# A change to a kernel

A Trainium2 kernel in Tile. Each change is traced through the code before it is run; then its result is given, and at the end why.

## The inputs

From the reference program:

~~~python
D_MODEL = 2048
BATCH = 1
SEQ = 512
DEPTH = 1
CTX_LEN = 256
GRID_W = 64
N_DIR = 2
D_MIX = D_MODEL
SSD_WIDTH = D_MIX // 2
GDN_WIDTH = D_MIX - SSD_WIDTH
SSD_HEAD_DIM = 64
SSD_HEADS = SSD_WIDTH // SSD_HEAD_DIM
SSD_GROUPS = 2
SSD_HEADS_PER_GROUP = SSD_HEADS // SSD_GROUPS
SSD_STATE = 128
SSD_CONV_DIM = SSD_WIDTH + 2 * SSD_GROUPS * SSD_STATE
GDN_HEAD_DIM = 128
GDN_HEADS = GDN_WIDTH // GDN_HEAD_DIM
GDN_CONV_DIM = 3 * GDN_WIDTH
CONV_K = 5
CHUNK = 128
EPS = 1e-6
OFF_XBC = D_MIX
OFF_DT = OFF_XBC + SSD_CONV_DIM
OFF_QKV = OFF_DT + N_DIR * SSD_HEADS
OFF_BETA = OFF_QKV + GDN_CONV_DIM
OFF_ALPHA = OFF_BETA + N_DIR * GDN_HEADS
IN_DIM = OFF_ALPHA + N_DIR * GDN_HEADS
DEPTH_2 = 2
PLE_DIM = 256
N_EVEN = (DEPTH_2 + 1) // 2
N_ODD = DEPTH_2 // 2
CHUNK_2 = 64
CONV_W = 4
A_DK = 128
A_WIDTH = D_MODEL // 2
A_HEADS = A_WIDTH // A_DK
A_DV = A_WIDTH // A_HEADS
A_QK = A_HEADS * A_DK
B_WIDTH = D_MODEL // 2
B_BLOCK = 128
B_BLOCKS = B_WIDTH // B_BLOCK
LRU_C = 8.0
def setup_inputs(seed=0):
    out = dict(first_inputs(seed))
    for name, value in second_inputs(seed + 1).items():
        if name != "x":
            out[name + "_2"] = value
    return out
def setup_inputs(seed=0):
    import zlib
    import numpy as np
    out = dict(_drawn_inputs(seed))
    spreads = {}
    factors = {'ctx': 3.457,
     'c_ctx': 4.806,
     'b_ada': 4.068,
     'post_norm_w': 3.183,
     'conv_ssd_b': 6.318,
     'ssd_d': 4.496,
     'ssd_norm_w': 3.596,
     'gdn_norm_w': 6.105,
     'e_norm_2': 4.794,
     'a_lb_logits_2': 8.0,
     'a_norm_2': 8.0,
     'b_conv_b_2': 3.45,
     'b_b_r_2': 8.0,
     'b_b_i_2': 5.551,
     'o_norm_2': 6.565,
     'c_conv_b_2': 200.0,
     'c_b_i_2': 64.0,
     'c_norm_2': 30.631,
     'ple_norm_2': 39.088,
     'final_norm_2': 20.534}
    for name, (base, spread) in spreads.items():
        noise = np.random.default_rng([zlib.crc32(name.encode()), seed]).standard_normal(out[name].shape)
        drawn = base * np.exp(spread * noise) if base else spread * noise
        out[name] = jnp.asarray(drawn.astype(out[name].dtype))
    for name, factor in factors.items():
        out[name] = (out[name] * factor).astype(out[name].dtype)
    return out
~~~

## The kernel

This version passes the check below. Parts that the changes do not touch are left out, as marked.

~~~python
# ... lines 1 to 3 stand in the diff
from concourse import mybir
from concourse.masks import make_identity
F32 = mybir.dt.float32
F32R = mybir.dt.float32r
AF = mybir.ActivationFunctionType
ALU = mybir.AluOpType
PSUM = bass.MemoryType.PSUM
# ... lines 11 to 17 stand in the diff
def _blocks(w, ncol=P):
    k, m = w.shape
    return np.ascontiguousarray(w.reshape(k // P, P, m // ncol, ncol).transpose(2, 1, 0, 3))
def layout(I):
    vec, off = [], {}
# ... lines 23 to 32 left out
    put("pre", I["pre_norm_w"][0])
    put("post", I["post_norm_w"][0])
    for j in range(5):
        put(f"cs{j}", I["conv_ssd_w"][0, j])
# ... lines 37 to 59 left out
    A = {"vec": np.ascontiguousarray(np.concatenate(vec, axis=1))}
    f32 = np.float32
    sc = np.zeros((96, 4), f32)
# ... lines 63 to 71 left out
    oc = np.zeros((64, 1), f32)
# ... lines 73 to 75 left out
    A["drow"] = np.ascontiguousarray(np.repeat(I["ssd_d"][0], 64)[None])
    A["crow"] = np.ascontiguousarray(I["c"])
    A["xT"] = np.ascontiguousarray(I["x"][0].T).reshape(16, P, 512)
    A["ctxT"] = np.ascontiguousarray(I["ctx"][0].T).reshape(16, P, 256)
    A["pT"] = np.ascontiguousarray(I["p_2"][:, 0].transpose(0, 2, 1)).reshape(2, 2, P, 512)
    wa = I["w_ada"][0]
    A["wada"] = np.ascontiguousarray(
        wa[:, :4096].reshape(16, P, 2, 16, P).transpose(3, 1, 0, 2, 4)).reshape(16, P, 16, 256)
    A["wgate"] = np.ascontiguousarray(wa[:, 4096:].T).reshape(16, P, 2048)
    wi = I["w_in"][0]
    small = np.zeros((2048, P), f32)
# ... lines 87 to 100 left out
    osm = np.zeros((2048, 64), f32)
# ... lines 102 to 105 left out
    A["plew"] = np.ascontiguousarray(np.stack([_blocks(I["ple_w_2"][i]) for i in range(2)]))
    A["pgate"] = np.ascontiguousarray(np.stack([_blocks(I["ple_gate_w_2"][i]) for i in range(2)]))
    A["bwr"] = np.ascontiguousarray(I["b_w_r_2"][0])
    A["bwi"] = np.ascontiguousarray(I["b_w_i_2"][0])
    return A, off
class Prog:
# ... lines 112 to 114 left out
    def v(self, name, j=0, n=1):
        o, _ = self.off[name]
# ... lines 117 to 134 left out
    def gemm(self, blocks, kc=16):
        for _ in self.gemm_steps(blocks, kc):
            pass
    def gemm_steps(self, blocks, kc=16):
        nc, wp = self.nc, self.wp
        uses, total = {}, {}
        for b in blocks:
            for _, _, ap, key in b["acts"]:
                total[key] = total.get(key, 0) + 3 * kc
        qk = min(4, kc)
        for q in (self.order if kc == 16 else range(kc // qk)):
            sp = []
            for b in blocks:
                m = b["src"].shape[2]
                with self.tc.high_priority():
                    r = wp.tile([P, qk, m], F32, tag="wr", name="wr", bufs=self.wr_bufs)
                    nc.sync.dma_start(r, b["src"][:, q * qk:(q + 1) * qk, :])
                    hi = wp.tile([P, qk, m], F32R, tag="wh", name="wh", bufs=self.w_bufs)
                    lo = wp.tile([P, qk, m], F32R, tag="wl", name="wl", bufs=self.w_bufs)
# ... lines 154 to 156 left out
            for kk in range(qk):
                k = q * qk + kk
                for b, (hi, lo) in zip(blocks, sp):
# ... lines 160 to 165 left out
                    for w, x, ap, key in seq:
# ... lines 167 to 170 left out
                        yield
        for b in sorted(blocks, key=lambda b: not b.get("first")):
            b["done"](*[a[2] for a in b["acts"]])
    def gemm_tokens(self, src, done):
        nc, wp = self.nc, self.wp
        n = src.shape[2]
        ps = [self.pm.tile([P, 512], F32, tag="mm", name="mm") for _ in range(4)]
        ks = [4 * q + k for q in self.order for k in range(4)]
        for k0 in range(0, 16, 512 // n):
            kn = ks[k0:k0 + 512 // n]
            with self.tc.high_priority():
                r, hi, lo = (wp.tile([P, len(kn), n], dt, tag=t, name=t, bufs=b) for t, dt, b in
                             (("wr", F32, self.wr_bufs), ("wh", F32R, self.w_bufs), ("wl", F32R, self.w_bufs)))
                nc.sync.dma_start(r, src[:, kn[0]:kn[-1] + 1])
                nc.scalar.activation(out=hi, in_=r, func=AF.Copy)
                nc.vector.tensor_tensor(out=lo, in0=r, in1=hi.bitcast(F32), op=SUB)
            for c in range(4):
                t = slice(c * P, (c + 1) * P)
                for i, k in enumerate(kn):
                    first, last = k0 + i == 0, k0 + i == 15
                    nc.tensor.matmul(ps[c][:, :n], self.xh[k][:, t], lo[:, i], start=first, stop=False)
                    nc.tensor.matmul(ps[c][:, :n], self.xl[k][:, t], hi[:, i], start=False, stop=False)
                    nc.tensor.matmul(ps[c][:, :n], self.xh[k][:, t], hi[:, i], start=False, stop=last)
        for c in range(4):
            done(c, ps[c][:, :n])
    def weave(self, steps, n, weight):
        self.steps, self.left, self.weight = steps, n, weight
    def feed(self, w):
        if self.steps is None:
            return
        n = int(self.left * w / max(self.weight, w) + 0.5)
        self.left -= n
# ... lines 203 to 208 stand in the diff
        self.steps = None
    def lat(self, src, hi, lo, done):
        m = src.shape[2]
        ps = self.pm.tile([P, 512], F32, tag="mm", name="mm")
        return dict(src=src, acts=[(hi, lo, ps[:m, :], id(ps))], done=done)
    def sc(self, name="sc"):
        return self.pq.tile([P, 512], F32, tag="sc", name=name)
    def split(self, raw, hi, lo, scale=None):
        nc = self.nc
        if scale is None:
            nc.scalar.activation(out=hi, in_=raw, func=AF.Copy)
            nc.vector.tensor_tensor(out=lo, in0=raw, in1=hi.bitcast(F32), op=SUB)
        else:
            nc.scalar.activation(out=hi, in_=raw, func=AF.Identity, scale=scale)
            nc.vector.scalar_tensor_tensor(out=lo, in0=raw, scalar=scale, in1=hi.bitcast(F32),
                                           op0=MUL, op1=SUB)
    def rsqrt_rows(self, acc, n, out, tmp):
# ... lines 226 to 233 left out
        nc.scalar.activation(out=out, in_=tmp, func=AF.Exp, scale=-0.5)
# ... lines 235 to 244 left out
    def startup(self):
        nc, D = self.nc, self.D
        self.xh, self.xl, self.ch, self.cl = [], [], [], []
        with self.tc.tile_pool(name="st", bufs=2, side="right") as st:
# ... lines 249 to 251 left out
            for i, n in enumerate(("c", "cc")):
                nc.scalar.activation(out=th[:, :, i], in_=self.v(n, 0, 16), func=AF.Tanh, scale=0.5)
# ... lines 254 to 262 left out
            def modulation(k):
                pr = self.sc("pr")
                for q in range(8):
# ... lines 266 to 268 left out
                    wl = st.tile([P, 2, 256], F32R, name="wal", bufs=6)
                    nc.scalar.activation(out=wh, in_=w, func=AF.Copy)
                    (nc.gpsimd if q % 4 == 3 else nc.vector).tensor_tensor(out=wl, in0=w, in1=wh.bitcast(F32), op=SUB)
                    for j in range(2):
                        for i, x in enumerate((wl, wh)):
# ... lines 274 to 285 left out
                nc.vector.tensor_scalar(out=m[:, 1, :], in0=m[:, 1, :], scalar1=1.0,
                                        scalar2=self.v("pre", k), op0=ADD, op1=MUL)
            def square(k):
                for raw, pool, tag, n, src in ((xr, self.ap, "hi", 512, D["xT"]), (cr, self.cx, "chi", 256, D["ctxT"])):
                    raw.append(pool.tile([P, n], F32, tag=tag, name="raw"))
                    nc.sync.dma_start(raw[k], src[k])
# ... lines 292 to 341 left out
    def conv5(self, ps, is_lat, taps, bias, out, th):
# ... lines 343 to 352 left out
        if bias is None:
            nc.scalar.activation(out=out, in_=ps, func=AF.Identity, scale=taps[2])
        else:
            nc.scalar.activation(out=out, in_=ps, func=AF.Identity, scale=taps[2], bias=bias)
# ... lines 357 to 361 left out
    def both(self, src, done, share=None):
        m = src.shape[2]
        ps = self.pm.tile([P, 512], F32, tag="mm", name="mm")
        if share is None:
# ... lines 366 to 368 left out
        return dict(src=src, keep=(ps, pc),
                    acts=[(self.xh, self.xl, ps[:m, :], "l%d" % id(ps)),
                          (self.ch, self.cl, pc[:m, o:o + 256], "c%d" % id(pc))], done=done)
    def conv_block(self, names, j, has_bias, sink):
        taps = [self.h(names + str(i), j) for i in range(5)]
        bias = self.h("cb", j) if has_bias else None
        def done(ps, pc=None):
            outs = []
            for p, n, t in ((pc, 256, "c"), (ps, 512, "l")):
                if p is None:
# ... lines 379 to 386 left out
    def small_done(self, ps, pc):
        nc, b1 = self.nc, self.b1
        with self.tc.tile_pool(name="sm", bufs=1, side="right") as st:
# ... lines 390 to 401 left out
            nc.scalar.activation(out=ax, in_=ax, func=AF.Exp, scale=-1.0)
# ... lines 403 to 407 left out
            nc.scalar.activation(out=ax[32:64], in_=x[32:64], func=AF.Tanh, scale=0.5)
# ... lines 409 to 438 left out
            for src, s1, s2, g0 in ((a, self.AAs, self.AAg, 64), (sp, self.dts, self.beg, 32),
                                    (de, self.DEs, self.DEg, 64), (ea, self.EAs, self.EAg, 64)):
                for c0, c1 in ((0, 4), (4, 6)):
                    q = self.sc("smt")
                    for c in range(c0, c1):
                        nc.tensor.transpose(q[:, (c - c0) * 96:(c - c0 + 1) * 96],
                                            src[:, c * P:(c + 1) * P], self.ident[:96, :96])
# ... lines 446 to 452 left out
    def ssd_pool_tiles(self):
        pass
    def ssd_bc(self, kind, lat, ctx):
        nc, sp = self.nc, self.sp
        if kind == "C":
# ... lines 458 to 466 left out
    def to_tm(self, dst, lat, ctx, eng="act"):
        nc = self.nc
        for src, c0, n in ((ctx, 0, 2), (lat, 2, 4)):
            q = self.sc("ttm")
            self.transposes(q, None, [src[:, i * P:(i + 1) * P] for i in range(n)])
# ... lines 472 to 484 left out
    def ssd_unit(self, u, xt):
# ... lines 486 to 492 left out
        for d in (1, 0):
            order = (1, 0, 5, 4, 3, 2) if d else (0, 1, 2, 3, 4, 5)
            r0 = 16 * d + h0
            H = None
            for i, c in enumerate(order):
# ... lines 498 to 506 left out
                if i < 5:
# ... lines 508 to 513 left out
                    if H is None:
# ... lines 515 to 526 left out
    def ssd_diag(self, u, c, xt, y, yo, e, drow):
# ... lines 528 to 536 left out
        for r in range(4):
# ... lines 538 to 540 left out
            nc.scalar.activation(out=Z[:, r], in_=self.cbL[:, c - 2], func=AF.Copy, scale=self.dts[:, c, b:b + 1])
# ... lines 542 to 558 left out
    def gdn_prep(self, h):
        nc, g = self.nc, self.gp
        v6 = lambda a: a.rearrange("p (c n) -> p c n", n=P)
        kf = g.tile([P, 768], F32, name="kf")
        nc.sync.dma_start(kf, self.kD[h])
# ... lines 564 to 577 left out
        kt = g.tile([P, 6, P], F32, name="kt")
        ss = g.tile([P, 6], F32, name="ss")
        junk = g.tile([P, P], F32, name="junk", bufs=1)
        for c0, n in ((0, 4), (4, 2)):
            q = self.sc("kT")
            self.transposes(q, None, [kf[:, (c0 + i) * P:(c0 + i + 1) * P] for i in range(n)])
            nc.scalar.activation(out=kt[:, c0:c0 + n], in_=v6(q[:, :n * P]), func=AF.Copy)
            for i in range(n):
                nc.scalar.activation(out=junk, in_=q[:, i * P:(i + 1) * P], func=AF.Square,
                                     accum_out=ss[:, c0 + i:c0 + i + 1])
        nc.sync.dma_start(self.ktD[h], kt)
# ... lines 589 to 596 left out
        vt = g.tile([P, 6, P], F32, name="vt")
        for c0, n in ((0, 4), (4, 2)):
            q = self.sc("vT")
            self.transposes(q, None, [vf[:, (c0 + i) * P:(c0 + i + 1) * P] for i in range(n)])
            nc.vector.tensor_tensor(out=vt[:, c0:c0 + n], in0=v6(q[:, :n * P]),
                                    in1=ss[:, c0:c0 + n].unsqueeze(2).to_broadcast([P, n, P]), op=MUL)
        nc.sync.dma_start(self.vtD[h], vt)
        X = g.tile([P, 768], F32, name="X")
        for c0, n in ((0, 4), (4, 2)):
            q = self.sc("kk")
            for i in range(n):
                s = slice((c0 + i) * P, (c0 + i + 1) * P)
                nc.tensor.matmul(q[:, i * P:(i + 1) * P], kf[:, s], kf[:, s], start=True, stop=True)
            nc.vector.tensor_tensor(out=X[:, c0 * P:(c0 + n) * P], in0=q[:, :n * P],
                                    in1=E[:, c0 * P:(c0 + n) * P], op=MUL)
        nc.sync.dma_start(self.XD[h], X)
        Xc = g.tile([P, 6, 32], F32, name="Xc", bufs=1)
        Xv = v6(X)
# ... lines 615 to 646 left out
    def phase_a(self):
# ... lines 648 to 651 left out
        self.kD, self.vD = dt("kD", [8, P, 768]), dt("vD", [8, P, 768])
        self.ED = dt("ED", [8, P, 512])
        self.ktD, self.vtD = dt("ktD", [8, P, 6, P]), dt("vtD", [8, P, 6, P])
# ... lines 655 to 662 left out
        X, B, C = (lambda j: xbc[j]), (lambda g: xbc[8 + g]), (lambda g: xbc[10 + g])
# ... lines 664 to 679 left out
        bx = lambda j, **k: self.both(X(j), cb("cs", j, True, sink_x(j)), **k)
        bB = lambda g, **k: self.both(B(g), cb("cs", 8 + g, True, lambda l, c: self.ssd_bc("B", l, c)), **k)
        def bC(g):
            taps = cb("cs", 10 + g, True, lambda l, c: self.ssd_bc("C", l, c))
            return self.lat(C(g), self.xh, self.xl, lambda ps: taps(ps))
        bk = lambda h: self.both(K(h), cb("cg", 8 + h, False, sink_kv(self.kD, h)))
# ... lines 686 to 690 left out
        self.gemm([bB(0, share=(s0, 0)), bx(0, share=(s0, 256)), bx(1, share=(s1, 0)),
                   dict(self.both(D["w_small"], small, share=(s1, 256)), first=True)])
# ... lines 693 to 712 left out
        self.b2 = tc.alloc_tile_pool(name="b2", bufs=1, side="right")
        with tc.tile_pool(name="gp", bufs=1, side="right") as self.gp:
# ... lines 715 to 723 left out
            self.qf = []
            for h in range(2):
                for _ in self.query(h):
                    pass
            self.gemm([self.lat(D["w_z"][0], self.xh, self.xl, lambda ps: setattr(self, "z0", ps))])
    def query(self, h):
        yield from self.gemm_steps([self.lat(self.D["w_qkv"][h], self.xh, self.xl, lambda ps: self.query_conv(h, ps))])
    def query_conv(self, h, ps):
        o = self.b2.tile([P, 512], F32, name="qf", bufs=2)
# ... lines 733 to 745 stand in the diff
        ZB = g.tile([P, 6, 32], F32, name="ZB")
        WF = g.tile([P, 6, 32], F32, name="WF")
        nc.vector.transpose(out=fl(ZB), in_=fl(WB))
        nc.vector.transpose(out=fl(WF), in_=fl(ZF))
        D = [self.Dg[:, h, d] for d in range(2)]
        R, H = self.R32, self.R64
        W = [g.tile([P, 6, P], F32, name=f"W{d}", bufs=2) for d in range(2)]
        for d in range(2):
            nc.gpsimd.memset(W[d], 0.0)
# ... lines 755 to 778 stand in the diff
        def prod(n, lhs, rhs):
            q = self.sc("mg")
            v = q[:, 0:6 * n].rearrange("p (c n) -> p c n", n=n)
            for c in range(6):
                nc.tensor.matmul(v[:, c], lhs[:, c], rhs[:, c], start=True, stop=True)
            return v
        neg = lambda o, i: nc.vector.tensor_scalar(out=o, in0=i, scalar1=-1.0, scalar2=None, op0=MUL)
# ... lines 786 to 817 stand in the diff
        for d, c in enumerate(cs):
# ... lines 819 to 850 stand in the diff
                nc.vector.scalar_tensor_tensor(out=Sn[d], in0=S[d], scalar=self.ETb[:, 32 + 8 * d + h, c:c + 1],
                                               in1=q[:, 0:P], op0=MUL, op1=ADD)
        return vns, Sn
# ... lines 854 to 863 stand in the diff
        for d in range(2):
            e = self.load(g, f"qe{d}", [P, 512], self.EA[64 + 8 * d + h].partition_broadcast(P))
            nc.vector.tensor_tensor(out=e, in0=e, in1=qf, op=MUL)
            qe.append(e)
        Y = []
# ... lines 869 to 872 left out
        q = self.sc("qk")
        for c in range(4):
            s = slice(c * P, (c + 1) * P)
            nc.tensor.matmul(q[:, s], kf[:, 256 + c * P:384 + c * P], qf[:, s], start=True, stop=True)
# ... lines 877 to 879 left out
        sq = g.tile([P, 512], F32, name="sqq", tag="sqq", bufs=2)
        nc.scalar.activation(out=sq, in_=qf, func=AF.Square)
        q = self.sc("qn")
        for c in range(4):
            nc.tensor.matmul(q[:, c:c + 1], sq[:, c * P:(c + 1) * P], self.ones[:, 0:1], start=True, stop=True)
# ... lines 885 to 896 stand in the diff
                nc.tensor.matmul(q[:, 0:P], Y[d][:, c - 2], vn[d], start=False, stop=True)
                if i < 2:
                    nc.scalar.activation(out=o[:, c - 2], in_=q[:, 0:P], func=AF.Copy)
                else:
# ... lines 901 to 907 stand in the diff
            nc.scalar.activation(out=junk, in_=o[:, c], func=AF.Square, accum_out=ss[:, c:c + 1])
        t = g.tile([P, 4], F32, name="tq")
        nc.vector.tensor_scalar(out=rq, in0=rq, scalar1=float(P) ** -0.5, scalar2=None, op0=MUL)
        nc.vector.tensor_tensor(out=t, in0=rq, in1=rq, op=MUL)
        nc.vector.tensor_tensor(out=ss, in0=ss, in1=t, op=MUL)
        nc.vector.tensor_scalar(out=ss, in0=ss, scalar1=1.0 / P, scalar2=EPS, op0=MUL, op1=ADD)
        nc.gpsimd.tensor_tensor(out=ss, in0=ss, in1=self.mhalf, op=ALU.pow)
# ... lines 915 to 918 left out
    def zgate(self, ps, pool, pin=lambda ins: ins):
        nc = self.nc
        zs = pool.tile([P, 512], F32, name="zs")
        pin(nc.scalar.activation(out=zs, in_=ps, func=AF.Tanh, scale=0.5))
        pin(nc.vector.scalar_tensor_tensor(out=zs, in0=zs, scalar=1.0, in1=ps, op0=ADD, op1=MUL))
        return zs
    def phase_b(self):
        nc, tc, D = self.nc, self.tc, self.D
        self.yF = self.dr.tile([16, P, 512], F32, name="yF")
        with (tc.tile_pool(name="cq", bufs=1) as self.cv, tc.tile_pool(name="gq", bufs=1, side="right", reuse_waits="tile") as g):
            self.gq = g
            self.pads_lat(self.cv)
            c6, big = [P, 6, P], [P, 512]
            for n, shape, bufs in (("kf", [P, 768], 2), ("kt", c6, 2), ("vt", c6, 2), ("t1", [P, 6, 64], 1),
                                   ("yg", big, 4), ("El", big, 1), ("qe0", big, 1), ("qe1", big, 1), ("Yf", big, 1),
                                   ("sqq", big, 2), ("X", c6, 1), ("W0", c6, 2), ("ZF", [P, 6, 32], 1),
                                   ("WB", [P, 6, 32], 1), ("ZB", [P, 6, 32], 1), ("WF", [P, 6, 32], 1)):
                g.tile(shape, F32, name=n, bufs=bufs, **(dict(tag="sqq") if n == "sqq" else {}))
# ... lines 937 to 944 left out
            self.par = g.tile([P, 2], F32, name="par")
            for b in range(4):
                nc.gpsimd.memset(self.par[32 * b:32 * b + 32, 0:1], float(1 - b % 2))
                nc.gpsimd.memset(self.par[32 * b:32 * b + 32, 1:2], float(b % 2))
# ... lines 949 to 953 left out
            def finish(h):
                q = self.sc("oT")
                self.transposes(q, None, [o[h][:, c] for c in range(4)])
                y = g.tile([P, 512], F32, name="yo", tag="sqq", bufs=2)
                nc.vector.scalar_tensor_tensor(out=y, in0=q, scalar=gn, in1=z[h], op0=MUL, op1=MUL)
                nc.sync.dma_start(self.yF[8 + h], y)
            def gate(m, ps):
                t = self.zgate(ps, self.b2)
                if m >= 8:
                    z[m - 8] = t
# ... lines 964 to 971 stand in the diff
                    else:
                        steps = self.gemm_steps([self.lat(D["w_z"][m], self.xh, self.xl, lambda ps: gate(m, ps))])
                    for i, _ in enumerate(steps):
# ... lines 975 to 1011 stand in the diff
        yg = self.load(g, "yg", [P, 512], self.yr[h], bufs=4)
        nc.vector.scalar_tensor_tensor(out=yg, in0=yg, scalar=0.5, in1=z, op0=MUL, op1=MUL)
        self.ygs.append(yg)
        if h % 4 == 0:
# ... lines 1016 to 1021 left out
    def ssd_norm(self):
        nc, g, acc = self.nc, self.gq, self.ssq
        self.rsqrt_rows(acc, 512, acc, [g.tile([P, 512], F32, name="sqq", tag="sqq", bufs=2) for _ in range(2)])
# ... lines 1025 to 1030 left out
    def acts(self, order=(0, 1, 2, 3)):
        self.order = order
        self.xh, self.xl = [None] * 16, [None] * 16
    def act(self, k, raw, scale=None):
        hi = self.ap.tile([P, raw.shape[1]], F32R, tag="hi", name="hi")
        lo = self.ap.tile([P, raw.shape[1]], F32R, tag="lo", name="xlo")
        self.split(raw, hi, lo, scale)
        self.xh[k], self.xl[k] = hi, lo
    def act_from(self, src, order):
        self.acts(order)
        for q in order:
            for k in range(4 * q, 4 * q + 4):
                self.act(k, self.load(self.rw, "araw", [P, 512], src[k], bufs=3))
    def stage(self, src, n, done, group=4, extra=(), filler=None):
        js = list(range(n))
        self.gemm([self.lat(src[j], self.xh, self.xl, (lambda ps, j=j: done(j, ps))) for j in js[:group]])
        m = 0
        for j in js[group:]:
            self.gemm([self.lat(src[j], self.xh, self.xl, (lambda ps, j=j: done(j, ps)))])
            while m < (j - group + 1) * len(extra) // (n - group):
# ... lines 1051 to 1060 left out
    def sqtmp(self, pool):
        return [pool.tile([P, 512], F32, tag="sq", name="sq", bufs=2) for _ in range(2)]
    def merge(self):
# ... lines 1064 to 1067 left out
        with tc.tile_pool(name="mp", bufs=1, side="right") as g:
            self.act_from(self.yF, (0, 2, 1, 3))
            self.ple_in(g, 1)
            cb = self.load(g, "cb", [P, 2048], D["crow"][0].partition_broadcast(P))
            wg = g.tile([P, 2048], F32, name="wg", bufs=2)
            nc.scalar.activation(out=wg, in_=cb, func=AF.Tanh, scale=0.5)
            nc.vector.scalar_tensor_tensor(out=cb, in0=wg, scalar=1.0, in1=cb, op0=ADD, op1=MUL)
            gp = g.tile([P, 16], F32, name="gp")
            for k in range(16):
                wg = self.load(g, "wg", [P, 2048], D["wgate"][k], bufs=2)
# ... lines 1078 to 1108 left out
    def ple_in(self, g, n):
        self.ph, self.pl = [], []
        for k in range(2 * n):
            r = self.load(g, "pr", [P, 512], self.D["pT"][k // 2, k % 2])
# ... lines 1113 to 1117 left out
    def ple(self, i, m, g):
# ... lines 1119 to 1125 left out
        self.gemm([dict(src=self.D["plew"][i, m], done=done,
# ... lines 1127 to 1139 left out
    def scaled(self, pool, ps, rows, tag, bufs=2):
# ... lines 1141 to 1143 left out
    def silu_rows(self, pool, ps, tag, bufs=2, out=None):
        nc = self.nc
        zh = self.scaled(pool, ps, self.Rh, "zh")
        o = out if out is not None else pool.tile([P, 512], F32, tag=tag, name=tag, bufs=bufs)
# ... lines 1148 to 1163 left out
    def even(self):
        nc, tc, D = self.nc, self.tc, self.D
        self.yF = self.dr.tile([16, P, 512], F32, name="yF2")
        with tc.tile_pool(name="ep", bufs=1, side="right") as g:
# ... lines 1168 to 1211 left out
            nc.scalar.activation(out=t0, in_=t0, func=AF.Exp, scale=-1.0)
# ... lines 1213 to 1237 left out
            def xb_done(n):
                def f(ps):
# ... lines 1240 to 1243 left out
                    wr = self.load(g, "wr_", [P, P], D["bwr"][n])
                    wi = self.load(g, "wi_", [P, P], D["bwi"][n])
                    q = self.sc("rg")
                    nc.tensor.matmul(q, wr, xc, start=True, stop=True)
                    nc.scalar.activation(out=a, in_=q, func=AF.Tanh, scale=0.5, bias=hr[:, n:n + 1])
                    q = self.sc("rg")
                    nc.tensor.matmul(q, wi, xc, start=True, stop=True)
                    nc.scalar.activation(out=gx, in_=q, func=AF.Tanh, scale=0.5, bias=hi[:, n:n + 1])
# ... lines 1252 to 1259 left out
                    if n % 2:
                        for _, _, _, u in pend:
                            nc.scalar.activation(out=u, in_=u, func=AF.Sqrt, scale=-1.0)
# ... lines 1263 to 1270 left out
            def values(j):
                vt = [g.tile([P, 4, P], F32, name="vt", bufs=3) for _ in range(2)]
                def done(c, ps):
                    for i in range(2):
                        nc.scalar.activation(out=vt[i][:, c], in_=ps[:, i * P:(i + 1) * P], func=AF.Copy,
                                             scale=Rc[:, c:c + 1])
                self.gemm_tokens(D["e_v"][j], done)
                return vt
            for n in range(8):
                one(32 + n, xb_done(n))
            for h in range(8):
# ... lines 1282 to 1286 left out
                def zbd(ps):
                    y = self.silu_rows(g, ps, "zb", 2)
                    hs = self.load(g, "hs", [P, 512], self.hsD[h])
# ... lines 1290 to 1292 left out
                if h % 2 == 0:
                    vt = values(h // 2)
                else:
                    one(24 + h, zd)
                o = self.hgrn(h, box["q"], kT[h], bT[h], vt[h % 2])
# ... lines 1298 to 1305 left out
    def head_scale(self, g, o, n):
        nc = self.nc
        ss = g.tile([P, 4], F32, name="sso")
        junk = g.tile([P, n], F32, name="junk")
        for c in range(4):
            nc.scalar.activation(out=junk, in_=o[:, c], func=AF.Square, accum_out=ss[:, c:c + 1])
# ... lines 1312 to 1315 left out
    def hgrn(self, h, q, k, b, vt):
# ... lines 1317 to 1323 left out
        last = b[:, 127:512:128].unsqueeze(2).to_broadcast([P, 4, P])
        nc.vector.tensor_tensor(out=c4(ke), in0=last, in1=c4(b), op=SUB)
        nc.scalar.activation(out=ke, in_=ke, func=AF.Exp)
        nc.gpsimd.tensor_tensor(out=ke, in0=ke, in1=k, op=MUL)
        kt = g.tile([P, 4, P], F32, name="kt_")
        t = self.sc("kT")
        self.transposes(t, None, [ke[:, c * P:(c + 1) * P] for c in range(4)])
        nc.scalar.activation(out=kt, in_=c4(t), func=AF.Copy)
# ... lines 1332 to 1364 left out
        S = None
        for c in range(4):
            t = self.sc("oh")
            nc.tensor.matmul(t[:, 0:P], at[:, c], vt[:, c], start=True, stop=(S is None))
            if S is not None:
                nc.tensor.matmul(t[:, 0:P], qd[:, c * P:(c + 1) * P], S, start=False, stop=True)
            nc.scalar.activation(out=o[:, c], in_=t[:, 0:P], func=AF.Copy)
            if c < 3:
                t = self.sc("sh")
                nc.tensor.matmul(t[:, 0:P], kt[:, c], vt[:, c], start=True, stop=True)
                Sn = g.tile([P, P], F32, name="S", bufs=2)
# ... lines 1376 to 1380 left out
                S = Sn
        self.head_scale(g, o, P)
        return o
    def tail(self, i, wname, res, nxt, order):
        nc, tc, D = self.nc, self.tc, self.D
        with tc.tile_pool(name=f"tp{i}", bufs=1, side="right") as g:
# ... lines 1387 to 1423 left out
            for c in slice(0, 256), slice(256, 512):
# ... lines 1425 to 1432 left out
                for k in range(16):
# ... lines 1434 to 1436 left out
                    if k % 2 == 2 - 1:
                        ks = slice(k - 2 + 1, k + 1)
                        nc.sync.dma_start(self.out[ks, :, c].rearrange("k p n -> p k n"), H[:, ks, c])
    def odd(self):
        nc, tc, D = self.nc, self.tc, self.D
        self.yF = self.dr.tile([16, P, 512], F32, name="yF3")
        with tc.tile_pool(name="op", bufs=1, side="right") as g:
# ... lines 1444 to 1460 left out
                    o = g.tile([P, 512], F32, name="qk", bufs=4)
# ... lines 1462 to 1468 left out
            def values(j):
                vt = [g.tile([P, 4, 257], F32, name="vt", bufs=4) for _ in range(2)]
                def done(c, ps):
                    for i in range(2):
                        nc.scalar.activation(out=vt[i][:, c, 0:256], in_=ps[:, i * 256:(i + 1) * 256], func=AF.Copy,
                                             scale=Rc[:, c:c + 1])
# ... lines 1475 to 1493 left out
            def finish(h, o, gts):
                for i in range(2):
                    q = self.sc("oT")
                    self.transposes(q, None, [o[:, c, i * P:(i + 1) * P] for c in range(4)])
                    y = g.tile([P, 512], F32, name="y3", bufs=2)
                    nc.vector.scalar_tensor_tensor(out=y, in0=q, scalar=cnh[:, 2 * h + i:2 * h + i + 1], in1=gts[i],
                                                   op0=MUL, op1=MUL)
                    nc.sync.dma_start(self.yF[2 * h + i], y)
            for h in range(8):
# ... lines 1503 to 1512 left out
                if h % 2 == 0:
                    vt = values(h // 2)
# ... lines 1515 to 1573 left out
    def mlstm(self, h, q, k, vt):
# ... lines 1575 to 1582 left out
        W = self.load(g, "Wm", [P, 512], self.cD[h].partition_broadcast(P), bufs=2)
# ... lines 1584 to 1596 left out
        C = None
        for c in range(4):
# ... lines 1599 to 1604 left out
            if c < 3:
                t = self.sc("cm")
                nc.tensor.matmul(t[:, 0:257], kw[:, c], vt[:, c], start=True, stop=True)
                Cn = g.tile([P, 257], F32, name="C", bufs=2)
# ... lines 1609 to 1613 left out
                C = Cn
# ... lines 1615 to 1620 left out
        junk = g.tile([P, 256], F32, name="junk")
# ... lines 1622 to 1633 left out
        self.order = (0, 1, 2, 3)
        with (tc.tile_pool(name="dr", bufs=1, space=DRAM) as self.dr,
              tc.tile_pool(name="cp", bufs=1) as self.cp,
              tc.tile_pool(name="wp", bufs=1) as self.wp,
# ... lines 1638 to 1689 left out
    I = {k: np.asarray(v) for k, v in inputs.items()}
# ... lines 1691 to 1702 left out
~~~

## The check

Each version is built for the chip and then run in the instruction-level simulator with its race detector on. The run must end, and the outputs must be finite and agree with the reference within bounds. A version can fail by a data race, a semaphore race, a deadlock, NaN or inf, wrong values, a read of memory that it has not written, or a refusal by the build. The simulator fills memory that was never written with NaN and refuses most reads of bytes that still belong to an earlier tile. Tile gives a tile its slot at its first write; tiles of one tag take their slots in the order in which the code first writes them, while other ready work may be reordered; a deadlock over slots is found when the kernel is built. The race detector takes semaphore waits and drains, with what follows from them, as order. Queue order serves between TensorE's matmuls and transposes, except in the row-tile case below; on another engine it does not order a compute instruction's write after an earlier compute instruction's read, whatever the distance. It also counts as data races, when nothing orders them, two engines on one PSUM bank and 32-partition quadrant, reads included; two matmuls from different row tiles of one tiling mode into one bank and quadrant; and two Pool instructions in which different Q7 cores both read or both write the same 16 partitions, the cores being counted from each operand's start partition. A wait on an engine's compute instruction covers its earlier compute instructions. Most reads of SBUF or PSUM bytes last written under another tensor's name are refused, padding included.

## Change 1, to the kernel above

~~~diff
--- before.py
+++ after.py
@@ -1,3 +1,4 @@
+import itertools
 import numpy as np
 import concourse.bass as bass
 import concourse.tile as tile
@@ -11,7 +12,7 @@
 DRAM = bass.MemoryType.DRAM
 P = 128
 EPS = 1e-6
-FEED = dict(f0=20, q1=12, q2=8, q3=9, q4=9, ks=7, vn=7, sc=7, qk=8, so=4)
+FEED = dict(f0=20, q1=20, q2=22, q3=20, q4=20, ks=10, vn=10, sc=15, qk=10, so=10, p0=1, x7=20)
 MUL, ADD, SUB, MAX, MIN = ALU.mult, ALU.add, ALU.subtract, ALU.max, ALU.min
 def _fm(v):
     return np.ascontiguousarray(v).reshape(-1, P).T
@@ -203,6 +204,17 @@
         self.weight -= w
         for _ in range(n):
             next(self.steps, None)
+    def run_slots(self, chain, other=None, skip=0, scale=1.0):
+        while True:
+            try:
+                name = next(chain)
+            except StopIteration as e:
+                return e.value
+            if skip > 0:
+                skip -= 1
+            elif other is not None:
+                next(other, None)
+            self.feed(FEED[name] * scale)
     def feed_all(self):
         for _ in self.steps:
             pass
@@ -733,13 +745,14 @@
         th = self.cv.tile([P, 512], F32, tag="cth", name="cth", bufs=1)
         self.conv5(ps, True, [self.h(f"cg{i}", h) for i in range(5)], None, o, th)
         self.qf.append(o)
+    def gdn_data(self, h, hd):
+        ld = lambda n, s, src: self.load(self.gq, n, s, src, bufs=2)
+        hd.update(kf=ld("kf", [P, 768], self.kD[h]), kt=ld("kt", [P, 6, P], self.ktD[h]),
+                  vt=ld("vt", [P, 6, P], self.vtD[h]))
     def gdn_load(self, h):
         nc, g = self.nc, self.gq
         ld = lambda n, s, src, **k: self.load(g, n, s, src, **k)
         X = ld("X", [P, 6, P], self.XD[h].rearrange("p (c n) -> p c n", n=P))
-        kf = ld("kf", [P, 768], self.kD[h], bufs=2)
-        kt = ld("kt", [P, 6, P], self.ktD[h], bufs=2)
-        vt = ld("vt", [P, 6, P], self.vtD[h], bufs=2)
         ZF = ld("ZF", [P, 6, 32], self.LT[h, 0].rearrange("c b r n -> (b r) c n"))
         WB = ld("WB", [P, 6, 32], self.LT[h, 1].rearrange("c b r n -> (b r) c n"))
         fl = lambda t: t.rearrange("p c n -> p (c n)")
@@ -755,24 +768,22 @@
         for b in range(4):
             nc.scalar.activation(out=W[0][R[b], :, R[b]], in_=WF[R[b]], func=AF.Copy)
             nc.scalar.activation(out=W[1][R[b], :, R[b]], in_=WB[R[b]], func=AF.Copy)
-        r1 = g.tile([P, 6, 32], F32, name="r1")
-        r2 = g.tile([P, 6, 32], F32, name="r2")
         for b in range(4):
             nc.gpsimd.tensor_tensor(out=self.X32[R[b], :, R[b ^ 1]], in0=X[R[b], :, R[b ^ 1]],
                                     in1=D[b & 1][R[b]].unsqueeze(2).to_broadcast([32, 6, 32]), op=MUL)
         for a in range(2):
             nc.gpsimd.tensor_tensor(out=self.X64[H[a], :, H[1 - a]], in0=X[H[a], :, H[1 - a]],
                                     in1=D[a][H[a]].unsqueeze(2).to_broadcast([64, 6, 64]), op=MUL)
-        ev, od = self.par[:, 0:1], self.par[:, 1:2]
-        for o, e, q in ((r1, ZF, ZB), (r2, WB, WF)):
-            nc.vector.tensor_scalar(out=o, in0=q, scalar1=od, scalar2=None, op0=MUL)
-            nc.vector.scalar_tensor_tensor(out=o, in0=e, scalar=ev, in1=o, op0=MUL, op1=ADD)
         t1 = self.t1
         nc.scalar.activation(out=t1[R[0], :, 0:32], in_=ZF[R[0]], func=AF.Copy)
         nc.scalar.activation(out=t1[R[1], :, 32:64], in_=ZF[R[1]], func=AF.Copy)
         nc.scalar.activation(out=t1[R[2], :, 0:32], in_=ZB[R[2]], func=AF.Copy)
         nc.scalar.activation(out=t1[R[3], :, 32:64], in_=ZB[R[3]], func=AF.Copy)
-        return dict(kf=kf, kt=kt, vt=vt, W=W, r1=r1, r2=r2)
+        ev, od = self.par[:, 0:1], self.par[:, 1:2]
+        for e, o in ((ZF, ZB), (WB, WF)):
+            nc.vector.tensor_scalar(out=o, in0=o, scalar1=od, scalar2=None, op0=MUL)
+            nc.vector.scalar_tensor_tensor(out=o, in0=e, scalar=ev, in1=o, op0=MUL, op1=ADD)
+        return dict(W=W, r1=ZB, r2=WF)
     def gdn_merge(self, hd):
         nc, g = self.nc, self.gq
         R, H, W, r1, r2 = self.R32, self.R64, hd["W"], hd["r1"], hd["r2"]
@@ -786,32 +797,32 @@
         q1 = prod(32, self.X32, r1)
         for b in range(4):
             nc.scalar.activation(out=self.X32[R[b], :, R[b ^ 1]], in_=q1[R[b]], func=AF.Copy)
-        self.feed(FEED["q1"])
+        yield "q1"
         q2 = prod(32, self.X32, r2)
         t1 = self.t1
-        qc = g.tile([P, 6, 32], F32, name="qc")
+        qc = g.tile([P, 6, 32], F32, tag="ZF", name="qc")
         nc.vector.transpose(out=qc.rearrange("p c n -> p (c n)"), in_=q2.rearrange("p c n -> p (c n)"))
         neg(t1[R[1], :, 0:32], qc[R[0]])
         neg(t1[R[2], :, 32:64], qc[R[3]])
         for b in range(4):
             neg(W[1 - (~b & 1)][R[b], :, R[b ^ 1]], q2[R[b]])
-        self.feed(FEED["q2"])
+        yield "q2"
         q3 = prod(64, self.X64, t1)
         for a in range(2):
             nc.scalar.activation(out=self.X64[H[a], :, H[1 - a]], in_=q3[H[a]], func=AF.Copy)
-        t2 = g.tile([P, 6, 64], F32, name="t2")
+        t2 = g.tile([P, 6, 64], F32, tag="X", name="t2")
         nc.scalar.activation(out=t2[H[0]], in_=W[1][H[0], :, H[0]], func=AF.Copy)
         nc.scalar.activation(out=t2[H[1]], in_=W[0][H[1], :, H[1]], func=AF.Copy)
-        self.feed(FEED["q3"])
+        yield "q3"
         q4 = prod(64, self.X64, t2)
         neg(W[0][H[0], :, H[1]], q4[H[0]])
         neg(W[1][H[1], :, H[0]], q4[H[1]])
-        self.feed(FEED["q4"])
+        yield "q4"
     def load(self, pool, name, shape, src, bufs=1):
         t = pool.tile(shape, F32, name=name, bufs=bufs)
         self.nc.sync.dma_start(t, src)
         return t
-    def gdn_step(self, h, hd, cs, S, last=False):
+    def gdn_step(self, h, hd, cs, S, tag, last=False):
         nc, g = self.nc, self.gq
         kf, kt, vt, W = hd["kf"], hd["kt"], hd["vt"], hd["W"]
         rs, vns, ves = [], [None, None], []
@@ -819,32 +830,32 @@
             if S[d] is None:
                 rs.append(vt[:, c])
                 continue
-            r = g.tile([P, P], F32, name="r", bufs=2)
+            r = g.tile([P, P], F32, name="r" + tag, bufs=2)
             q = self.sc("ks")
             nc.tensor.matmul(q[:, 0:P], kf[:, c * P:(c + 1) * P], S[d], start=True, stop=True)
             nc.vector.scalar_tensor_tensor(out=r, in0=q[:, 0:P], scalar=self.EAg[:, c, 8 * d + h:8 * d + h + 1],
                                            in1=vt[:, c], op0=MUL, op1=ADD)
             rs.append(r)
         if S[0] is not None:
-            self.feed(FEED["ks"])
+            yield "ks"
         for d, c in enumerate(cs):
             q = self.sc("vn")
             nc.tensor.matmul(q[:, 0:P], W[d][:, c], rs[d], start=True, stop=True)
             if not last:
-                ve = g.tile([P, P], F32, name="ve", bufs=2)
+                ve = g.tile([P, P], F32, name="ve" + tag, bufs=2)
                 nc.vector.tensor_scalar(out=ve, in0=q[:, 0:P], scalar1=self.DDE[:, h, d, c:c + 1], scalar2=None, op0=MUL)
                 ves.append(ve)
             if c >= 2:
                 vns[d] = g.tile([P, P], F32, name="vn", bufs=2)
                 nc.scalar.activation(out=vns[d], in_=q[:, 0:P], func=AF.Copy, scale=self.Dg[:, h, d, c:c + 1])
-        self.feed(FEED["vn"])
+        yield "vn"
         if last:
             return vns, S
         Sn = [None, None]
         for d, c in enumerate(cs):
             q = self.sc("sn")
             nc.tensor.matmul(q[:, 0:P], kt[:, c], ves[d], start=True, stop=True)
-            Sn[d] = g.tile([P, P], F32, name=f"S{d}", bufs=2)
+            Sn[d] = S[d] if tag == "C" and S[d] is not None else g.tile([P, P], F32, name=f"{tag}{d}", bufs=1 + (tag == "S"))
             if S[d] is None:
                 nc.scalar.activation(out=Sn[d], in_=q[:, 0:P], func=AF.Copy)
             else:
@@ -854,10 +865,10 @@
     def gdn_ctx(self, h, hd):
         S = [None, None]
         for i in range(2):
-            _, S = self.gdn_step(h, hd, (i, 1 - i), S)
-            self.feed(FEED["sc"])
+            _, S = yield from self.gdn_step(h, hd, (i, 1 - i), S, "C")
+            yield "sc"
         hd["S"] = S
-    def gdn_lat(self, h, hd, qf):
+    def gdn_lat(self, h, hd, qf, before):
         nc, g, kf = self.nc, self.gq, hd["kf"]
         E = self.load(g, "El", [P, 512], self.ED[h])
         qe = []
@@ -885,12 +896,14 @@
         rq = g.tile([P, 4], F32, name="rq")
         nc.vector.tensor_scalar(out=rq, in0=q[:, 0:4], scalar1=EPS, scalar2=None, op0=ADD)
         nc.gpsimd.tensor_tensor(out=rq, in0=rq, in1=self.mhalf, op=ALU.pow)
-        o = g.tile([P, 4, P], F32, name="o")
         S = hd["S"]
-        self.feed(FEED["qk"])
+        yield "qk"
         for i in range(4):
             cs = 2 + i, 5 - i
-            vn, Sn = self.gdn_step(h, hd, cs, S, last=(i == 3))
+            vn, Sn = yield from self.gdn_step(h, hd, cs, S, "S", last=(i == 3))
+            if i == 0:
+                before()
+                o = g.tile([P, 4, P], F32, name="o")
             for d, c in enumerate(cs):
                 q = self.sc("og")
                 nc.tensor.matmul(q[:, 0:P], qe[d][:, (c - 2) * P:(c - 1) * P], S[d], start=True, stop=False)
@@ -901,7 +914,7 @@
                     nc.vector.tensor_tensor(out=o[:, c - 2], in0=q[:, 0:P], in1=o[:, c - 2], op=ADD)
             S = Sn
             if i < 3:
-                self.feed(FEED["so"])
+                yield "so"
         ss = g.tile([P, 4], F32, name="sso")
         junk = g.tile([P, P], F32, name="junk")
         for c in range(4):
@@ -964,8 +977,7 @@
                 else:
                     self.ssd_gate(m, t)
             def others():
-                order = "z1 q2 z8 z2 q3 z9 q4 z10 z3 q5 z11 q6 z4 z12 q7 z13 z5 z6 z14 z7 z15"
-                n = 0
+                order = "z1 z2 z3 z4 z8 q2 z9 q3 z10 q4 z11 q5 z12 q6 z13 q7 z14 z5 z6 z7 z15"
                 for kind, m in ((w[0], int(w[1:])) for w in order.split()):
                     if kind == "q":
                         steps = self.query(m)
@@ -975,37 +987,38 @@
                         if i == 24:
                             if len(self.ygs) == 4:
                                 self.ssd_norm()
-                        if i % 24 == 20:
-                            if n < 8 and o[n] is not None and z[n] is not None:
-                                finish(n)
-                                n += 1
                         yield
                 if len(self.ygs) == 4:
                     self.ssd_norm()
-                assert n == 7
                 finish(7)
             E = mybir.EngineType
             with tc.manual_schedule(engines={E.PE}):
                 wm = sum(FEED[n] for n in ("q1", "q2", "q3", "q4"))
                 wc = FEED["ks"] + 2 * FEED["vn"] + 2 * FEED["sc"]
+                print("EV", 21/(FEED["f0"]+wm+wc+(7+FEED["x7"]/10)*(FEED["qk"] + 4 * (FEED["ks"] + FEED["vn"]) + 3 * FEED["so"]))*np.array([FEED["f0"]+wm+wc,FEED["qk"] + 4 * (FEED["ks"] + FEED["vn"]) + 3 * FEED["so"]]))
                 wl = FEED["qk"] + 4 * (FEED["ks"] + FEED["vn"]) + 3 * FEED["so"]
-                self.weave(others(), 21 * 48, FEED["f0"] + 8 * (wm + wc + wl))
+                tail = FEED["x7"] / 10
+                self.weave(others(), 21 * 48, FEED["f0"] + wm + wc + (7 + tail) * wl)
                 with tc.manual_schedule(engines={E.SP}):
                     with tc.high_priority():
                         hd = self.gdn_load(0)
+                        self.gdn_data(0, hd)
                     self.feed(FEED["f0"])
                 self.ssd_gate(0, self.zgate(self.z0, self.b2, tc.keep_in_program_order))
-                self.gdn_merge(hd)
-                self.gdn_ctx(0, hd)
+                self.run_slots(self.gdn_merge(hd))
+                self.run_slots(self.gdn_ctx(0, hd))
+                nx = self.gdn_load(1)
                 for h in range(8):
-                    nx = self.gdn_load(h + 1) if h < 7 else None
-                    o[h] = self.gdn_lat(h, hd, self.qf[h])
+                    pre = iter(())
                     if h < 7:
-                        self.gdn_merge(nx)
-                        self.gdn_ctx(h + 1, nx)
+                        self.gdn_data(h + 1, nx)
+                        pre = itertools.chain(self.gdn_merge(nx), self.gdn_ctx(h + 1, nx))
+                    o[h] = self.run_slots(self.gdn_lat(h, hd, self.qf[h], lambda: finish(h - 1) if h else None), pre, FEED["p0"], 1.0 if h < 7 else tail)
+                    for _ in pre:
+                        pass
+                    hd, nx = nx, self.gdn_load(h + 2) if h < 6 else None
                     if h in (0, 2):
                         self.gdn_solve(4 + h, g, nc.vector)
-                    hd = nx
                 self.feed_all()
     def ssd_gate(self, h, z):
         nc, g = self.nc, self.gq
~~~

### Trace

1. Hunks in order.
   - `import itertools`. The `FEED` constants change, and `p0` and `x7` are new.
   - `run_slots` is a driver over generators.
   - `gdn_data` now holds the kf/kt/vt loads (2 slots each).
   - `gdn_load` drops r1 and r2. It computes in place into ZB and WF, after the t1 copies.
   - `gdn_merge` becomes a generator. qc takes tag "ZF" and t2 takes tag "X".
   - `gdn_step` gets `tag`: rC/rS and veC/veS with 2 slots each, C0/C1 with 1 slot, S0/S1 with 2.
   - `gdn_lat` allocates `o` after `before()`.
   - `others` has a new order and no `finish` inside the loop.
   - The main loop interleaves lat(h) with merge and ctx of h+1, and loads h+2 at the end of the iteration.

2. In-place selection. The old code made r1 = od*ZB + ev*ZF and r2 = od*WF + ev*WB. The new loop `for e, o in ((ZF, ZB), (WB, WF))` gives the same sums. Are the raw values still needed afterwards? The W copies read WF and WB earlier. The t1 copies from `ZB[R[2]]` and `ZB[R[3]]` now stand above the overwrite. All readers of raw data precede it in program order, and Tile tracks that write-after-read.

3. Tag "ZF" holds ZF(h+1), qc(h+1), ZF(h+2). The readers of ZF (VectorE transpose into WF, t1 copies, VectorE combine) are in `gdn_load`, before qc's transpose. The readers of qc (two `neg`) are in merge, and `gdn_load(h + 2)` comes after `for _ in pre: pass`. Tag "X" is alike: X is last read by the Pool products, t2 is last read by the q4 matmuls, then X(h+2) arrives. t2 is written whole by `t2[H[0]]` and `t2[H[1]]`, and qc by the transpose. No stale bytes are read.

4. X32, X64, t1, ZB and WF stay in use until merge(h+1) ends. `gdn_load(1)` follows merge(0), and load(h+2) follows merge(h+1). W0/W1 have 2 slots: at load(h+2) head h+1 is live, and head h's lat has returned. kf/kt/vt(h+1) are requested at the start of iteration h, when only h is live. No live tile is displaced.

5. Tag C has one slot, and lat(h) reads C(h) at i=0. Could C(h+1) be written earlier in code order?
   - Slot 1 (`qk`) is skipped by p0=1. Slot 2 (`ks`) runs pre to q1, and slot 3 (`vn`) to q2.
   - lat then emits its Sn update and the `og` matmuls, the last reads of C(h), and yields `so`.
   - Slots 4 and 5 run to q3 and q4, slot 6 to ctx `vn`. Only slot 7 emits the `sn` product that first writes C(h+1).
   - The order is right, so no slot cycle arises.
   
   On ctx's second trip `Sn[d] = S[d]` updates elementwise in place, after the `ks` matmul that reads it.

6. Other interleaved tags. `vn` is shared, but ctx has c in {0,1} and `if c >= 2` allocates none there. r and ve are split by tag. S0/S1 alternate over two slots, and the previous `og` is emitted before each reuse. Each `sc` tile printed in merge and step has its consumers emitted before the next yield, so none is left open across chains.

7. Feed arithmetic. Is z[h-1] set when `finish(h - 1)` is called, and is qf[h] there at lat(h)?
   - wm=82, wc=60, wl=120 and tail=2, so the weight is 20+82+60+9*120 = 1242 for 1008 steps.
   - By `int(self.left * w / max(self.weight, w) + 0.5)`: f0 16; merge 16, 18, 16, 16; ctx 8, 12, 8, 8, 12. Total 130, leaving 878 over 1080.
   - A 10-unit slot gives 8 while 10*left/weight stays below 8.5, which holds for 80 slots. So the fed count after k lat slots is 130+8k.

8. The done of block p runs on step 48p+1. finish(h-1) is called at k = 12h+3:
   - h=1: 250 fed, z8 (block 5) needs 241.
   - h=2: 346, z9 (block 7) needs 337.
   - h=4: 538, z11 needs 529.
   - h=6: 730, z13 needs 721.
   - From k=80 (770 fed) the slots give 9, 8, 9, 8, so 804 at the start of h=7. Three doubled slots of 17 give 855, and z14 needs 817.
   
   h=3 and h=5 have the same margin of 9. z is never None.

9. qf[h] is read at 130+96h fed. h=2: 322 against 289. h=5: 610 against 577. h=7: 804 against 769. The two qf slots: q2's conv comes on step 289, k=20, inside lat(1), after lat(0). q7 comes at 769, k=80, inside lat(6), after lat(5)'s reads. Both close.

10. `zs` shows no bufs in a pool of bufs=1, so take one slot. z8's gate is at 241, finish(0) at 250, z9's gate at 337. The pattern repeats up to z14 at 817, finish(6) at 855, z5's gate at 865. Each `finish` is emitted before the next `zs` write, so even one slot makes no forward wait with PE held in program order.

11. `finish(7)` needs o[7]. The generator yields 1008 times and `finish(7)` lies behind the 1009th `next`. In h=7 nine further slots of 17 take 153, total 1008 exactly. Rounding never exceeds `left`. So `finish(7)` runs in `feed_all`, after o[7] is assigned.

12. `o` is one slot. `before()` reads o[h-1] and then `o = g.tile(...)` is made, so the old readers come first. The first `o` write is the `og` copy below it. The yo tile shares tag sqq with short-lived tiles only.

13. yg has 4 slots. z0 to z3 fill them, and `ssd_norm` runs at i == 24 of z4, before z4's done. z4 to z7 fill the next four, and the norm runs inside z15. At most four are live, and `ssq` is renewed at h=4 after the norm.

14. `gdn_solve` now follows load(h+2), with ZB and WF live. Its body is left out, so its tags cannot be checked. By index, solve(4) ends iteration 0 and load(4) ends iteration 2; solve(6) ends iteration 2 and load(6) ends iteration 4. The producers stay ahead if a call covers two heads, as the step of 2 in its argument suggests.

15. Generators and space. merge has 4 yields and ctx 5. lat has 12, giving 11 advances, so pre is exhausted and `hd["S"]` is set before the swap. At h=6 `nx` becomes None and iteration 7 does not use it. Space: r, ve and C add 3072 B. r1, r2, qc and t2 give back 3840 B at most. No growth. The `print` is plain arithmetic.

16. Engine legality. The VectorE in-place ops keep their SBUF operands on one start partition. The Pool products keep their shapes and partitions. The PSUM readers are the same as before.

17. Weighing. The riskiest new access is C(h+1) written into C(h)'s only slot, closed by the `og` matmuls emitted before the `so` yield. Next is `finish(h - 1)` on z[h-1], closed by the 9-step margin. The only thing open is the unseen `gdn_solve` body beside the live ZB and WF. The forecast is that the version passes.

Verdict before the run: it passes the check (chance of passing: 86 in 100).

### Result

The version passed the check.

## Why change 1 passed

A near version deadlocked:

~~~text
DeadlockException: Deadlock detected!
Tile yg_11361 (needed by I-11362, InstDMACopy from kernel.py::825) is waiting for a slot of tag 'yg' (without tag= or offset=, a tile's tag is its name) of pool 'gq' (bufs=4); all of that tag's slots are held by yg_10441, yg_8417, yg_8506, yg_9243.
Tile zs_9240 (needed by I-9241, InstActivation from kernel.py::935) is waiting for a slot of tag 'zs' (without tag= or offset=, a tile's tag is its name) of pool 'b2' (bufs=1); all of that tag's slots are held by zs_8923.
[cut]
~~~

From that version to this one (the hunks that bear on the fault; 9 others are left out):

~~~diff
--- before.py
+++ after.py
@@ -13,5 +13,5 @@
 P = 128
 EPS = 1e-6
-FEED = dict(f0=20, q1=14, q2=16, q3=9, q4=9, ks=10, vn=10, sc=7, qk=10, so=10, p0=1, x7=20)
+FEED = dict(f0=20, q1=20, q2=22, q3=20, q4=20, ks=10, vn=10, sc=15, qk=10, so=10, p0=1, x7=20)
 MUL, ADD, SUB, MAX, MIN = ALU.mult, ALU.add, ALU.subtract, ALU.max, ALU.min
 def _fm(v):
@@ -871,5 +869,5 @@
             yield "sc"
         hd["S"] = S
-    def gdn_lat(self, h, hd, qf):
+    def gdn_lat(self, h, hd, qf, before):
         nc, g, kf = self.nc, self.gq, hd["kf"]
         E = self.load(g, "El", [P, 512], self.ED[h])
@@ -899,5 +897,4 @@
         nc.vector.tensor_scalar(out=rq, in0=q[:, 0:4], scalar1=EPS, scalar2=None, op0=ADD)
         nc.gpsimd.tensor_tensor(out=rq, in0=rq, in1=self.mhalf, op=ALU.pow)
-        o = g.tile([P, 4, P], F32, name="o")
         S = hd["S"]
         yield "qk"
@@ -905,4 +902,7 @@
             cs = 2 + i, 5 - i
             vn, Sn = yield from self.gdn_step(h, hd, cs, S, "S", last=(i == 3))
+            if i == 0:
+                before()
+                o = g.tile([P, 4, P], F32, name="o")
             for d, c in enumerate(cs):
                 q = self.sc("og")
@@ -978,6 +978,5 @@
                     self.ssd_gate(m, t)
             def others():
-                order = "z1 q2 z8 z2 q3 z9 q4 z10 z3 q5 z11 q6 z4 z12 q7 z13 z5 z6 z14 z7 z15"
-                n = 0
+                order = "z1 z2 z3 z4 z8 q2 z9 q3 z10 q4 z11 q5 z12 q6 z13 q7 z14 z5 z6 z7 z15"
                 for kind, m in ((w[0], int(w[1:])) for w in order.split()):
                     if kind == "q":
@@ -989,12 +988,7 @@
                             if len(self.ygs) == 4:
                                 self.ssd_norm()
-                        if i % 24 == 20:
-                            if n < 8 and o[n] is not None and z[n] is not None:
-                                finish(n)
-                                n += 1
                         yield
                 if len(self.ygs) == 4:
                     self.ssd_norm()
-                assert n == 7
                 finish(7)
             E = mybir.EngineType
@@ -1019,5 +1014,5 @@
                         self.gdn_data(h + 1, nx)
                         pre = itertools.chain(self.gdn_merge(nx), self.gdn_ctx(h + 1, nx))
-                    o[h] = self.run_slots(self.gdn_lat(h, hd, self.qf[h]), pre, FEED["p0"], 1.0 if h < 7 else tail)
+                    o[h] = self.run_slots(self.gdn_lat(h, hd, self.qf[h], lambda: finish(h - 1) if h else None), pre, FEED["p0"], 1.0 if h < 7 else tail)
                     for _ in pre:
                         pass
~~~

The tight place is `zs`: the message gives it one slot in pool `b2`. A `z8` to `z14` gate tile stays live until its `finish`. A `zs` write that stands before that `finish` in the code waits forward on it and can close a cycle; the left-out lines hide the edge that ties `finish(0)` back to the stuck gate.

Near version: weight 20+48+44+9·120 = 1192. In its order `z8` is the third block (gate on step 145) and `z2` the fourth (gate on 193). `o[0]` is assigned only after about 1008·232/1192 ≈ 196 steps, and the next `i % 24 == 20` point is step 213. So `z2`'s gate stands before `finish(0)` and waits for a slot that only `finish(0)` can free. The message fits: `zs_9240` waits on `zs_8923`. Held yg 8417, 8506, 9243 and 10441, with 11361 waiting, read as z0, z1, z2, z3 and z4, which makes `zs_8923` likely `z8`'s tile. The yg wait then follows, since `ssd_norm` needs the stuck gate.

Here the new order puts a `q` block between the `z8` to `z14` gates, and `before()` calls `finish(h - 1)` at a fixed slot: `z8` at 241, `finish(0)` at 250, `z9` at 337; at the end 817, 855, then `z5` at 865. The slot rule comes from the message, the order from the code.

On a chip. No chip run of this version is shown, and a pass in the simulator leaves that open.

The trace in hindsight. The forecast was right. Step 10 decided it, with the step counts of steps 7 and 8: every `finish` falls after its own gate and before the next `zs` write. Recounted, 130 steps before lat(0), 8 per slot for 80 slots, 804 at h=7 and 855 after three doubled slots all hold, as do 241, 337, 817 and 865. Step 10 assumed one `zs` slot; the near message confirms `bufs=1`. Step 17 ranks C(h+1) as riskiest and omits the `zs` reuse that step 10 had closed. Step 14 rested on the left-out `gdn_solve` body and a guess from its argument; the pass settles that for the simulator only.

To carry over. When filler work is re-woven by step counts around a chain held in program order, count for each tile with one slot both bounds: its consumer must be emitted after its producer, and is safe before the next write of that tag, since a consumer emitted later can close a cycle if it depends on that write.
